# Modulated block: gated linear recurrence, S5 mixer and product-key expert layer

A Trainium2 kernel in raw Bass, and a series of changes to it. Each change is traced through the code, then its result is given.

The kernel runs a block over 1024 + 64 tokens: modulation, a convolution with a gated linear recurrence, an S5 state-space mixer, an output projection, and an expert layer that picks keys per head. Five engine programs run side by side on one SBUF `arena` whose word ranges are reused from stage to stage, so each reuse by another engine needs a semaphore between the old readers and the new writer. Up to the expert layer, PE fills the eight PSUM banks in the order of `plan`; `bank_full` counts filled banks, and `emptied["act"]` and `emptied["dve"]` count the banks each drainer has copied out. `bank_for` makes PE wait for the drain of the job eight places earlier, `filled` makes a drainer wait for its bank, and `stage_emptied` waits until every job up to the end of a stage is drained. On DVE, `link` raises `dve_chain` and waits for it, which orders one DVE instruction behind the previous one.

## The inputs

The reference program's inputs, by name, type and shape:

~~~text
x_prompt: float32 [1, 1024, 1024]
x_sample: float32 [1, 64, 1024]
cache_conv: float32 [1, 1, 3, 512]
state_lru: float32 [1, 1, 512]
state_s5_re: float32 [1, 1, 32, 64]
state_s5_im: float32 [1, 1, 32, 64]
c_prompt: float32 [1, 1024]
c_sample: float32 [1, 1024]
w_ada: float32 [1, 1024, 6144]
b_ada: float32 [1, 6144]
norm1: float32 [1, 1024]
norm2: float32 [1, 1024]
w_in: float32 [1, 1024, 1536]
conv_w: float32 [1, 4, 512]
conv_b: float32 [1, 512]
lru_wa: float32 [1, 8, 64, 64]
lru_ba: float32 [1, 512]
lru_wx: float32 [1, 8, 64, 64]
lru_bx: float32 [1, 512]
lru_lam: float32 [1, 512]
s5_a_re: float32 [1, 32, 64]
s5_a_im: float32 [1, 32, 64]
s5_log_dt: float32 [1, 32]
s5_b_re: float32 [1, 32, 64, 16]
s5_b_im: float32 [1, 32, 64, 16]
s5_c_re: float32 [1, 32, 16, 64]
s5_c_im: float32 [1, 32, 16, 64]
s5_d: float32 [1, 512]
s5_w_glu: float32 [1, 512, 512]
s5_b_glu: float32 [1, 512]
gn_lru: float32 [1, 512]
gn_s5: float32 [1, 512]
w_out: float32 [1, 1024, 1024]
peer_wq: float32 [1, 1024, 2048]
peer_keys: float32 [1, 8, 2, 128, 128]
peer_u: float32 [1, 16384, 1024]
peer_v: float32 [1, 16384, 1024]
norm_f: float32 [1024]
~~~

## The kernel

This version passes the check below. Parts that the changes do not touch are left out, as marked.

~~~python
from contextlib import ExitStack
import concourse.bass as bass
from concourse import mybir
F32 = mybir.dt.float32
F32R = mybir.dt.float32r
U32 = mybir.dt.uint32
ALU = mybir.AluOpType
ACT = mybir.ActivationFunctionType
AX = mybir.AxisListType
P = 128
DM = 1024
DK = DM // P
SEQ, DSEQ = 1024, 64
NT = SEQ + DSEQ
L = 8
NC, NCS = SEQ // L, DSEQ // L
DL = 512
ML = DL // P
DIN = 3 * DL
CW = 4
LRU_C = 8.0
G, GS, SP = 32, 16, 64
PAIRS = G // 2
HEADS, TOPK, NKEYS = 8, 16, 128
NTILE = 9
EPS = 1e-6
SLOTS = NC + 1 + NCS + 1
SFLAT = PAIRS * SLOTS
CHUNKS = [(0, 3, 384), (3, 3, 384), (6, 2, 320)]
TWO_PI = 6.283185307179586
MAGIC = 12582912.0
NEG = -3.0e38
NLINK = 18
PACK = {}
# ... lines 35 to 41 left out
NPACK = _at
ARENA = 49900
X0 = 0
XN = 9216
WADA = 9216
WIN = 18432
MROW, BROW = 30720, 36864
HT = 30720
XAP, XAS, GA = 9216, 13324, 13824
UT_, US_, U8_ = 0, 4096, 4608
XC, RG, IG, TG, HS = 39424, 22784, 27136, 31488, 35840
YL = 40192
OC, XR, TMP, RT, UG, TT, K0 = 9216, 18432, 18240, 22848, 26944, 31296, 35392
VV, MD, EE = 13824, K0, 0
YT_, YS_, Y8_ = 0, 4096, 4608
GYT, YS5, WGLU, WOUT, X1, MT, SQ = 9216, 13568, 17920, 19968, 28160, 37376, 0
XN2, H2T = 0, 9216
G1B = 46852
JUNK0, BBW, PWW, PWR, DDG, SEL = 43008, 45000, 45512, 45800, 46056, 46568
TMP256 = 44544
IALL, PICK, WQ, KEYS, QT, SB, WK = 17920, 21376, 27136, 31232, 33280, 35456, 37760
CAND, CW2, D1, D0, JUNK3 = 38016, 40320, 42624, 44928, 38400
PIX, PB, QB, CB, ITR = 8704, 22016, 26112, 30208, 46592
HHI, HLO, UR, UH, VR, VH, CBD, WR, WH, YB = 0, H2T, 17920, 19968, 22016, 26112, 30208, 32384, 36736, 41088
XL, NF, JUNK4 = 0, 10240, 12288
def trunk(nc, A, O):
    with ExitStack() as ctx:
        def sb(name, shape, dt=F32):
            return ctx.enter_context(nc.sbuf_tensor(name, shape, dt))
        def sem(name):
            return ctx.enter_context(nc.semaphore(name))
        base = nc.sbuf_base
        base += -base % 32
        arena = sb("arena", [P, ARENA])
        def placed(name, off, n):
            return nc.alloc_sbuf_tensor_at(name, [P, n], F32, offset=base + 4 * off)
# ... lines 78 to 81 left out
        def rounded(name, off, n):
            return nc.alloc_sbuf_tensor_at(name, [P, n], F32R, offset=base + 4 * off)
# ... lines 84 to 101 left out
        ps = [ctx.enter_context(nc.psum_tensor(f"ps{i}", [P, 512], F32)) for i in range(8)]
        coef = nc.dram_tensor("coef_dram", (64, P, 17, 2, 64), F32, kind="Internal").ap()
        x1d = nc.dram_tensor("x1_dram", (P, 9216), F32, kind="Internal").ap()
        def ar(off, n, parts=P):
            return arena[0:parts, off:off + n]
        def seg(buf, off, n, parts=P):
            return buf[0:parts, off:off + n]
        def par(name, parts=P):
            return prm[0:parts, PACK[name][0]:PACK[name][1]]
        ddg = ar(DDG, DL, GS)
# ... lines 112 to 127 left out
        def iall(a, n, t0, nt, h):
            v = ar(IALL + 1152 * a + P * t0, P * nt, n).rearrange("p (t j) -> p t j", t=nt)
            return v[:, :, bass.ds(TOPK * h, TOPK)]
        S = {}
        def s(name):
            if name not in S:
                S[name] = sem(name)
            return S[name]
        plan, where = [], {}
        def jobs(stage, n, who):
            for i in range(n):
                where[stage, i] = len(plan)
                plan.append(who(i) if callable(who) else who)
        jobs("mod", 12, "dve")
        jobs("modT", 1, "act")
        jobs("g1", 4, "act")
        jobs("h1T", 24, lambda i: "act" if i % 2 else "dve")
        jobs("z", 24, lambda i: "dve" if i < 12 else "act")
        jobs("us", 9, "act")
        jobs("gate", 24, "act")
        jobs("k0", 8, "act")
        jobs("rt", 8, "act")
        jobs("ug", 11, "act")
        jobs("v", 16, "dve")
        jobs("y", 16, "act")
        jobs("gyT", 12, "dve")
        jobs("glu", 12, "act")
        jobs("rms", 1, "dve")
        jobs("mix", 36, "dve")
        jobs("h2T", 24, lambda i: "act" if i % 2 else "dve")
        n_stage = {}
        for (stage, i) in where:
            n_stage[stage] = max(n_stage.get(stage, 0), i + 1)
        emptied = {"act": s("banks_emptied_by_act"), "dve": s("banks_emptied_by_dve")}
        bank_full = s("bank_full")
        def empties(upto, e):
            return sum(p == e for p in plan[:upto])
        def bank_for(pe, stage, i):
            j = where[stage, i]
            if j >= 8:
                pe.wait_ge(emptied[plan[j - 8]], empties(j - 7, plan[j - 8]))
            return ps[j % 8]
        def filled(eng, stage, i):
            j = where[stage, i]
            eng.wait_ge(bank_full, j + 1)
            return ps[j % 8]
        def stage_emptied(eng, stage, n=None):
            upto = where[stage, (n or n_stage[stage]) - 1] + 1
            for e in ("act", "dve"):
                if empties(upto, e):
                    eng.wait_ge(emptied[e], empties(upto, e))
        block = ctx.enter_context(nc.Block())
        def group(q, e):
            return 8 * (q // 2) + 2 * e + q % 2
        def cols(t):
            return (t * P, P) if t < 8 else (SEQ, DSEQ)
        def modulated(eng, who, stage, dst, sc, sh):
            for j in range(8):
                for q in range(3):
                    if plan[where[stage, 3 * j + q]] != who:
                        continue
                    b = filled(eng, stage, 3 * j + q)
                    width, g = (512, 0) if q < 2 else (DSEQ, 1)
                    at = NT * j + 512 * q
                    out = dst[:, at:at + width] if dst is h2_buf else ar(dst + at, width)
                    if who == "act":
                        nc.scalar.activation(out, b[:, 0:width], ACT.Identity, bias=mcol[:, sh + j, g:g + 1],
                                scale=sc[:, j, g:g + 1]).then_inc(emptied["act"], 1)
                    else:
                        nc.vector.tensor_scalar(out, b[:, 0:width], sc[:, j, g:g + 1], mcol[:, sh + j, g:g + 1],
                                                ALU.mult, ALU.add).then_inc(emptied["dve"], 1)
        @block.sync
        def _(sp):
            def load(dst, src, name, n=16):
                sp.dma_start(dst, src).then_inc(s(name), n)
# ... lines 203 to 206 left out
            for n in range(12):
                if n >= 2:
                    sp.wait_ge(bank_full, where["mod", n - 2] + 1)
                load(ar(WADA + 4096 * (n % 2), 4096).rearrange("p (k n) -> p k n", k=8),
                     wv[:, :, 512 * n:512 * n + 512], f"w_ada_in{n % 2}")
# ... lines 212 to 256 left out
            def store_block(b, buf):
                sp.wait_ge(s("c_moved"), 16 * b + 16)
                sp.dma_start(coef[:, :, bass.ds(b, 1), :, :].rearrange("g p b e n -> p g (b e n)"),
                             ar(CB + 8192 * buf, 8192).rearrange("p (g n) -> p g n", g=64)).then_inc(
                    s(f"coef_out{buf}"), 16)
# ... lines 262 to 269 left out
            sp.wait_ge(s("coef_out1"), 16 * 8)
            def load_experts(t, u, first, second=False):
                for e in range(0 if first else 2):
                    sp.wait_ge(s("s_bank_full"), 6 * t - 3 + 3 * e)
                    load(seg(u_in_buf, 1024 * e, 1024), A["ut"][bass.ds(2 * t + e, 1)].rearrange("t p n -> (t p) n"),
                         f"u_in{e}")
                if not first:
                    sp.wait_ge(s("w_weighed"), 6 * t)
                load(seg(c_in_buf, 0, 2176), coef[bass.ds(t, 1)].rearrange("t p b e n -> (t p) (b e n)"), "c_in")
                if not (first or second):
                    sp.wait_ge(s("v_bank_full"), 24 * (t - 1))
                load(seg(v_in_buf, 2048 * u, 2048), A["vt"][bass.ds(t, 1)].rearrange("t p n -> (t p) n"), f"v_in{u}")
# ... lines 282 to 298 left out
        def _(pool):
            nc.gpsimd.memset(ident[:, :], 0.0).then_inc(s("ident_zero"), 1)
            nc.gpsimd.memset(ones[:, :], 1.0).then_inc(s("const_ready"), 1)
            nc.gpsimd.iota(iota[:, :], [[1, P]], base=0, channel_multiplier=0,
                           allow_small_or_imprecise_dtypes=True).then_inc(s("const_ready"), 1)
            pool.wait_ge(s("ident_zero"), 1)
            nc.gpsimd.affine_select(out=ident[:, :], in_=ident[:, :], compare_op=ALU.not_equal, fill=1.0, base=0,
                                    pattern=[[-1, P]], channel_multiplier=1).then_inc(s("const_ready"), 1)
            pool.wait_ge(s("const_ready"), 3)
            for r in range(2):
                nc.gpsimd.tensor_copy(sel[:, r, :], ident[0:2, r:r + 1].to_broadcast([2, P])).then_inc(
                    s("const_ready"), 1)
            def decode(h):
                cnt = [0]
                def lk(ins):
                    cnt[0] += 1
                    ins.then_inc(s("decode_chain"), 1)
                    pool.wait_ge(s("decode_chain"), 11 * h + cnt[0])
# ... lines 317 to 348 left out
            with pool.Fori(0, HEADS) as h:
                decode(h)
            def onehots(b, first):
                nc.gpsimd.tensor_copy(ar(PIX, 64), ar(ITR, NT)[:, bass.ds(64 * b, 64)]).then_inc(s("i1_here"), 1)
                pool.wait_ge(s("i1_here"), b + 1)
                for g in range(0, 8, 2):
                    if not (first and g < 4):
                        pool.wait_ge(s("c_full"), 8 * b + g - 3)
                    nc.gpsimd.tensor_tensor(ar(PIX + 64 + g, 1), ar(PIX, 1), ar(PIX, 1), ALU.add)
                    for j in range(8):
                        last = nc.gpsimd.tensor_scalar(ar(PB + 1024 * (g % 4) + P * j, P), iota[:, :],
                                                       ar(PIX + 8 * g + j, 1), None, ALU.is_equal)
                    last.then_inc(s("p_ready"), 1)
                pool.wait_ge(s("p_ready"), 4 * b + 4)
            def u_rest(t):
                for e in range(2):
                    o = 1024 * e
                    pool.wait_ge(s(f"u_hi_ready{e}"), t + 1)
                    nc.gpsimd.tensor_tensor(u_lo[:, o:o + 1024], seg(u_in_buf, o, 1024), u_hi[:, o:o + 1024].bitcast(F32),
                                            ALU.subtract).then_inc(s(f"u_lo_ready{e}"), 1)
# ... lines 369 to 376 left out
            def v_rest(u, i):
                o = 2048 * u
                pool.wait_ge(s(f"v_hi_ready{u}"), i + 1)
                nc.gpsimd.tensor_tensor(v_lo[:, o:o + 2048], seg(v_in_buf, o, 2048), v_hi[:, o:o + 2048].bitcast(F32),
                                        ALU.subtract).then_inc(s(f"v_lo_ready{u}"), 1)
# ... lines 382 to 389 left out
        def _(pe):
            mm = nc.tensor.matmul
            full = lambda ins: ins.then_inc(bank_full, 1)
            pe.wait_ge(s("csil_ready"), 1)
            cs = csil[:, :].rearrange("p (k s) -> p k s", s=2)
# ... lines 395 to 411 left out
            def turn(stage, nd, src, srcs):
                for j in range(nd):
                    for q in range(3):
                        b = bank_for(pe, stage, 3 * j + q)
                        if q < 2:
                            for t in range(4):
                                last = nc.tensor.transpose(b[:, P * t:P * t + P], src(4 * q + t, j), ident[:, :])
                        else:
                            last = nc.tensor.transpose(b[:, 0:DSEQ], srcs(j), ident[0:DSEQ, 0:DSEQ])
                        full(last)
# ... lines 422 to 434 left out
            for t in range(NTILE):
                b = bank_for(pe, "us", t)
                c0, n = cols(t)
                for k in range(8):
                    last = mm(b[0:n, :], h[:, k, c0:c0 + n], w[:, k, 1024:1536], start=k == 0, stop=k == 7)
                full(last)
            for m in range(ML):
                pe.wait_ge(s("xc_ready"), 2 * (m + 1))
                for gate, name in enumerate(("wa", "wx")):
                    for q in range(3):
                        b = bank_for(pe, "gate", 6 * m + 3 * gate + q)
                        width = CHUNKS[q][2]
                        full(mm(b[:, 0:width], par(name)[:, P * m:P * m + P],
                                ar(XC + NT * m + 384 * q, width), start=True, stop=True))
            pe.wait_ge(s("oc_ready"), 1)
            oc = [ar(OC + 2304 * r, 2304).rearrange("p (a n) -> p a n", a=PAIRS) for r in range(2)]
            for q in range(8):
                b = bank_for(pe, "k0", q)
                for e in range(4):
                    g = group(q, e)
                    lo, pair = 64 * (g % 2), g // 2
                    for r in range(2):
                        last = mm(b[0:GS, P * e:P * e + P],
                                  bb[lo:lo + 64, r, GS * pair:GS * pair + GS], oc[r][lo:lo + 64, pair, 0:P],
                                  start=r == 0, stop=r == 1)
                full(last)
            pe.wait_ge(s("xr_ready"), 1)
            for q in range(8):
                b = bank_for(pe, "rt", q)
                for n in range(4):
                    pair, r = (4 * q + n) // 2, n % 2
                    last = nc.tensor.transpose(b[:, P * n:P * n + P], ar(XR + 2048 * r + P * pair, P), ident[:, :])
                full(last)
            stage_emptied(pe, "us")
            pe.wait_ge(s("u8_in"), 16 * L)
            uv = ar(UT_, 4096).rearrange("p (g n) -> p g n", g=G)
            u8 = ar(U8_, 4096, NCS).rearrange("p (g n) -> p g n", g=G)
            for q in range(11):
                b = bank_for(pe, "ug", q)
                for n, g in enumerate(range(3 * q, min(3 * q + 3, G))):
                    nc.tensor.transpose(b[:, 136 * n:136 * n + P], uv[:, g], ident[:, :])
                    last = nc.tensor.transpose(b[:, 136 * n + P:136 * n + 136], u8[:, g], ident[0:NCS, 0:NCS])
                full(last)
            stage_emptied(pe, "ug")
            rt = ar(RT, 4096).rearrange("p (a r n) -> p a r n", a=PAIRS, r=2)
            ug = ar(UG, 4352).rearrange("p (g n) -> p g n", g=G)
            for a in range(PAIRS):
                b = bank_for(pe, "v", a)
                for e in range(2):
                    for r in range(2):
                        last = mm(b[64 * e:64 * e + 64, 136 * r:136 * r + 136], rt[:, a, r, 64 * e:64 * e + 64],
                                  ug[:, 2 * a + e, :], start=True, stop=True)
                full(last)
            pe.wait_ge(s("toeplitz_in"), 16 * L)
            pe.wait_ge(s("state_ready"), 1)
            tt = ar(TT, 4096).rearrange("p (g n) -> p g n", g=G)
            st = [ar(VV + SFLAT * r, SFLAT).rearrange("p (a n) -> p a n", a=PAIRS) for r in range(2)]
            for q in range(16):
                b = bank_for(pe, "y", q)
# ... lines 494 to 541 left out
            pe.wait_ge(s("keys_in"), 16)
            def head(hd, hb, i, first=False):
                pe.wait_ge(s("kbuf_ready"), hd + 1)
                pe.wait_ge(s(f"wq_in{hb}"), 16 * i + 16)
# ... lines 546 to 577 left out
            pe.wait_ge(s("picksT_moved"), 9)
            def coef_block(b, first):
                for g in range(8):
                    if g % 2 == 0:
                        pe.wait_ge(s("p_ready"), 4 * b + g // 2 + 1)
                    pe.wait_ge(s("q_ready"), 8 * b + g + 1)
                    if not (first and g < 4):
                        pe.wait_ge(s("c_moved"), 16 * b + 2 * g - 6)
                    for j in range(8):
                        bank = ps[2 * (g % 4) + j // 4]
                        last = mm(bank[:, P * (j % 4):P * (j % 4) + P], ar(PB + 1024 * (g % 4) + P * j, P),
                                  ar(QB + 1024 * (g % 4) + P * j, P), start=True, stop=True)
                    last.then_inc(s("c_full"), 1)
# ... lines 591 to 597 left out
            parts = ((0, 0), (0, 1), (1, 0))
            def scores(t, u, first=False):
                ph = [v[:, :].rearrange("p (k n) -> p k n", k=8) for v in (h_hi, h_lo)]
                for e in range(2):
                    w = [v[:, 1024 * e:1024 * e + 1024].rearrange("p (k n) -> p k n", k=8) for v in (u_hi, u_lo)]
                    pe.wait_ge(s(f"u_lo_ready{e}"), t + 1)
                    for q, (k0, nk, width) in enumerate(CHUNKS):
# ... lines 605 to 612 left out
                        last.then_inc(s("s_bank_full"), 1)
            def values(t, u, i, first=False):
                pe.wait_ge(s(f"v_lo_ready{u}"), i + 1)
                pe.wait_ge(s("w_lo_ready"), 6 * t + 6)
# ... lines 617 to 649 left out
        def _(act):
            av = nc.scalar.activation
            done = lambda ins: ins.then_inc(emptied["act"], 1)
            act.wait_ge(s("params_in"), 32)
            av(csil[:, :], par("cT"), ACT.Sigmoid).then_inc(s("csig_ready"), 1)
            av(s5c[:, 0, :], par("ldt"), ACT.Exp).then_inc(s("s5_dt_ready"), 1)
            act.wait_ge(s("s5_lrdt_ready"), 1)
            av(s5c[:, 3, :], s5c[:, 1, :], ACT.Exp).then_inc(s("s5_mag_ready"), 1)
            av(s5c[:, 4, :], s5c[:, 1, :], ACT.Exp, scale=float(L)).then_inc(s("s5_mag_ready"), 1)
            act.wait_ge(s("lam_abs_ready"), 1)
            av(lrc[:, 4:8], lrc[:, 0:4], ACT.Exp, scale=-1.0).then_inc(s("lam_exp_ready"), 1)
            act.wait_ge(s("lam_w_ready"), 1)
            av(lrc[:, 12:16], lrc[:, 8:12], ACT.Ln).then_inc(s("lam_ln_ready"), 1)
# ... lines 663 to 701 left out
            for m in range(ML):
                for gate, (dst, bias) in enumerate(((RG, "ba"), (IG, "bx"))):
                    for q in range(3):
                        b = filled(act, "gate", 6 * m + 3 * gate + q)
                        width = CHUNKS[q][2]
                        last = av(ar(dst + NT * m + 384 * q, width), b[:, 0:width], ACT.Sigmoid,
                                  bias=par(bias)[:, m:m + 1])
                        done(last)
            act.wait_ge(s("lam_ready"), 1)
            act.wait_ge(emptied["act"], empties(where["gate", 23] + 1, "act"))
            for m in range(ML):
                av(ar(TG + NT * m, NT), ar(RG + NT * m, NT), ACT.Tanh, scale=lrc[:, 20 + m:21 + m]).then_inc(
                    s("tanh_ready"), 1)
            act.wait_ge(s("tanh_ready"), 4)
            for m in range(ML):
                av(ar(RG + NT * m, NT), ar(RG + NT * m, NT), ACT.Exp, scale=lrc[:, 16 + m:17 + m]).then_inc(
                    s("decay_ready"), 1)
            act.wait_ge(s("ratio_ready"), 1)
            av(ar(TG, 4352), ar(TG, 4352), ACT.Sqrt, scale=2.0).then_inc(s("root_ready"), 1)
            act.wait_ge(s("yl_ready"), 1)
            for q in range(8):
                b = filled(act, "k0", q)
                k0 = group(q, 0)
                done(nc.scalar.copy(ar(K0, 4096, GS).rearrange("p (g n) -> p g n", g=G)[:, k0:k0 + 7:2, :],
                                    b[0:GS, :].rearrange("p (g n) -> p g n", g=4)))
            for q in range(8):
                b = filled(act, "rt", q)
                done(nc.scalar.copy(ar(RT + 512 * q, 512), b[:, :]))
            for q in range(11):
                b = filled(act, "ug", q)
                n = 136 * (min(3 * q + 3, G) - 3 * q)
                done(nc.scalar.copy(ar(UG + 408 * q, n), b[:, 0:n]))
            for q in range(16):
                b = filled(act, "y", q)
                base, n = ((YT_, NC), (Y8_, NCS))[q // 8]
                out = ar(base, 4096, n).rearrange("p (k g i) -> p k g i", k=L, g=G)
                for e in range(4):
                    last = av(out[:, :, group(q % 8, e), :], b[0:n, P * e:P * e + P].rearrange("p (k i) -> p k i", k=L),
                              ACT.Gelu_apprx_tanh)
                done(last)
            for m in range(ML):
                for q, (k0, nk, width) in enumerate(CHUNKS):
                    b = filled(act, "glu", 3 * m + q)
                    done(av(ar(YS5 + NT * m + P * k0, width), b[:, 0:width], ACT.Sigmoid, bias=par("bglu")[:, m:m + 1]))
            act.wait_ge(s("yl_ready"), 1)
            stage_emptied(act, "gyT")
            av(ar(SQ, 4352), ar(YL, 4352), ACT.Square).then_inc(s("sq_ready"), 1)
            act.wait_ge(s("ys5_ready"), 1)
            av(ar(SQ + 4352, 4352), ar(YS5, 4352), ACT.Square).then_inc(s("sq_ready"), 1)
# ... lines 751 to 756 left out
                if t:
                    act.wait_ge(s("ssq3"), t)
                else:
                    act.wait_ge(s("ssq1"), NTILE)
                av(ar(JUNK3, 1024, n), ar(X1 + 1024 * t, 1024, n), ACT.Square, accum_out=rms3[0:n, t:t + 1]).then_inc(
                    s("ssq3"), 1)
            act.wait_ge(s("ms3_ready"), 2)
            av(rms3[:, 20:28], rms3[:, 10:18], ACT.Sqrt).then_inc(s("rt3_ready"), 1)
            av(rms3[0:DSEQ, 28:29], rms3[0:DSEQ, 18:19], ACT.Sqrt).then_inc(s("rt3_ready"), 1)
            act.wait_ge(s("a2_ready"), 1)
            modulated(act, "act", "h2T", h2_buf, a2, 24)
            act.wait_ge(s("keys_in"), 16)
            def head_moves(h, first):
                if not first:
                    act.wait_ge(s("s_full"), 2 * h)
                nc.scalar.copy(ar(WK, 256), ar(KEYS, 2048)[:, bass.ds(256 * h, 256)]).then_inc(s("kbuf_ready"), 1)
                for c in range(2):
                    act.wait_ge(s("q_full"), 2 * h + c + 1)
                    for q in range(3):
                        width = CHUNKS[q][2]
                        last = nc.scalar.copy(ar(QT + NT * c + 384 * q, width), ps[q][:, 0:width])
                    last.then_inc(s("q_moved"), 1)
                    act.wait_ge(s("s_full"), 2 * h + c + 1)
                    if not first:
                        act.wait_ge(s("scores_read"), 2 * h + c - 1)
                    for half in range(2):
                        nc.scalar.copy(ar(SB + 1152 * c + 512 * half, 512), ps[3 + half][:, :])
                    nc.scalar.copy(ar(SB + 1152 * c + 1024, P, DSEQ), ps[5][0:DSEQ, 0:P]).then_inc(s("s_moved"), 1)
            def softmax_exp(h):
                act.wait_ge(s("softmax_in"), h + 1)
                av(smx[:, 0:8, :], smx[:, 0:8, :], ACT.Exp)
                av(smx[0:DSEQ, 8, :], smx[0:DSEQ, 8, :], ACT.Exp).then_inc(s("softmax_exp"), 1)
            stage_emptied(act, "h2T")
            nc.scalar.copy(h_hi[:, :], seg(h2_buf, 0, 8704)).then_inc(s("h_split"), 1)
            head_moves(0, True)
            with act.Fori(1, HEADS) as h:
                head_moves(h, False)
                softmax_exp(h - 1)
            softmax_exp(HEADS - 1)
            for a in range(3):
                for q in range(3):
                    act.wait_ge(s("picksT_full"), 3 * a + q + 1)
                    width = (512, 512, DSEQ)[q]
                    nc.scalar.copy(ar(ITR + NT * a + 512 * q, width), ps[(3 * a + q) % 8][:, 0:width]).then_inc(
                        s("picksT_moved"), 1)
            def u_first(t):
                for e in range(2):
                    act.wait_ge(s(f"u_in{e}"), 16 * t + 16)
                    nc.scalar.copy(u_hi[:, 1024 * e:1024 * e + 1024], seg(u_in_buf, 1024 * e, 1024)).then_inc(
                        s(f"u_hi_ready{e}"), 1)
            def move_block(b, buf, first):
                if not first:
                    act.wait_ge(s(f"coef_out{buf}"), 8 * (b - buf))
                out = ar(CB + 8192 * buf, 8192).rearrange("p (i n) -> p n i", n=64)
                for g in range(8):
                    act.wait_ge(s("c_full"), 8 * b + g + 1)
                    for half in range(2):
                        n0 = 8 * g + 4 * half
                        nc.scalar.copy(out[:, n0:n0 + 4, :],
                                       ps[2 * (g % 4) + half][:, :].rearrange("p (n i) -> p n i", n=4)).then_inc(
                            s("c_moved"), 1)
# ... lines 818 to 824 left out
            def v_first(u, i):
                act.wait_ge(s(f"v_in{u}"), 16 * i + 16)
                nc.scalar.copy(v_hi[:, 2048 * u:2048 * u + 2048], seg(v_in_buf, 2048 * u, 2048)).then_inc(
                    s(f"v_hi_ready{u}"), 1)
            def gelus(t, u, first):
                if not first:
                    act.wait_ge(s("v_bank_full"), 24 * (t - 1))
                for j in range(7):
# ... lines 833 to 837 left out
                    if j > 0:
                        k0, nk, width = CHUNKS[(j - 1) % 3]
                        o = 2176 * u + NT * ((j - 1) // 3) + P * k0
                        act.wait_ge(s("w_weighed"), 6 * t + j)
                        nc.scalar.copy(w_hi[:, o:o + width], seg(w_in_buf, o, width)).then_inc(s("w_hi_ready"), 1)
            act.wait_ge(s("coef_out0"), 16 * 9)
            act.wait_ge(s("coef_out1"), 16 * 8)
# ... lines 845 to 869 left out
        def _(dve):
            V = nc.vector
            chain = [0]
            def link(ins):
                chain[0] += 1
                ins.then_inc(s("dve_chain"), 1)
                dve.wait_ge(s("dve_chain"), chain[0])
            def tt(o, a, b, op):
                return V.tensor_tensor(o, a, b, op)
            def ts(o, a, x, y, op0, op1=None):
                return V.tensor_scalar(o, a, x, y, op0, op1) if op1 is not None else V.tensor_scalar(o, a, x, None, op0)
            done = lambda ins: ins.then_inc(emptied["dve"], 1)
            C = lambda i: s5c[:, i, :]
            dve.wait_ge(s("csig_ready"), 1)
            tt(csil[:, :], csil[:, :], par("cT"), ALU.mult).then_inc(s("csil_ready"), 1)
            dve.wait_ge(s("s5_dt_ready"), 1)
            tt(C(1), C(0), par("are"), ALU.mult).then_inc(s("s5_lrdt_ready"), 1)
            link(tt(C(2), C(0), par("aim"), ALU.mult))
            link(ts(lrc[:, 16:20], par("lam"), -1.0, None, ALU.mult))
            tt(lrc[:, 0:4], par("lam"), lrc[:, 16:20], ALU.max).then_inc(s("lam_abs_ready"), 1)
            dve.wait_ge(s("lam_exp_ready"), 1)
            ts(lrc[:, 8:12], lrc[:, 4:8], 1.0, None, ALU.add).then_inc(s("lam_w_ready"), 1)
# ... lines 892 to 936 left out
            def b3(v, shape):
                return v.unsqueeze(2).to_broadcast(shape)
            def cmul(o_re, o_im, a_re, a_im, b_re, b_im, t1, neg=False, flag=None):
                tt(o_re, a_re, b_re, ALU.mult)
                link(tt(t1, a_im, b_im, ALU.mult))
                link(tt(o_re, o_re, t1, ALU.subtract))
                tt(o_im, a_im, b_re, ALU.mult)
                link(tt(t1, a_re, b_im, ALU.mult))
                if neg:
                    last = V.scalar_tensor_tensor(out=o_im, in0=o_im, scalar=-1.0, in1=t1, op0=ALU.mult,
                                                  op1=ALU.subtract)
                else:
                    last = tt(o_im, o_im, t1, ALU.add)
                if flag:
                    last.then_inc(s(flag), 1)
                    dve.wait_ge(s(flag), 1)
                else:
                    link(last)
# ... lines 955 to 975 left out
            def one_plus(dst, sc0, norm, name):
                link(ts(dst[:, :, :], mcol[:, sc0:sc0 + 8, :], 1.0, None, ALU.add))
                tt(dst[:, :, :], dst[:, :, :], par(norm).unsqueeze(2).to_broadcast([P, 8, 2]), ALU.mult).then_inc(
                    s(name), 1)
            one_plus(a1, 8, "norm1", "a1_ready")
            one_plus(a2, 32, "norm2", "a2_ready")
            dve.wait_ge(s("ssq1"), NTILE)
            def rnorm(src, mid, root, n8, ns, width, ms, rt):
                ts(mid[:, 0:n8], src[:, 0:n8], 1.0 / width, EPS, ALU.mult, ALU.add).then_inc(s(ms), 1)
                ts(mid[0:DSEQ, n8:n8 + ns], src[0:DSEQ, n8:n8 + ns], 1.0 / width, EPS, ALU.mult, ALU.add).then_inc(
                    s(ms), 1)
                dve.wait_ge(s(rt), 2)
                link(V.reciprocal(root[:, 0:n8], root[:, 0:n8]))
                link(V.reciprocal(root[0:DSEQ, n8:n8 + ns], root[0:DSEQ, n8:n8 + ns]))
# ... lines 990 to 1011 left out
            for m in range(ML):
                for dst, src, n in ((XC + NT * m, XAP + 1027 * m, SEQ), (XC + NT * m + SEQ, XAS + 67 * m, DSEQ)):
                    w = par("conv_w")
                    link(ts(ar(dst, n), ar(src + 3, n), w[:, 4 * m + 3:4 * m + 4], par("conv_b")[:, m:m + 1],
                            ALU.mult, ALU.add))
                    for k in range(3):
                        last = V.scalar_tensor_tensor(out=ar(dst, n), in0=ar(src + k, n),
                                                      scalar=w[:, 4 * m + k:4 * m + k + 1], in1=ar(dst, n),
                                                      op0=ALU.mult, op1=ALU.add)
                        if k < 2:
                            link(last)
                    last.then_inc(s("xc_ready"), 1)
            dve.wait_ge(s("states_out"), 16 * 8)
            dve.wait_ge(bank_full, where["us", 8] + 1)
            sh4 = [P, PAIRS, 9, GS]
            f4 = lambda off, k: ar(off, PAIRS * k * GS).rearrange("p (a k i) -> p a k i", a=PAIRS, k=k)
            dup = lambda v, k: q3(v).unsqueeze(2).to_broadcast([P, PAIRS, k, GS])
            pb = lambda v, k: v.unsqueeze(3).to_broadcast([P, PAIRS, k, GS])
            cmul(f4(OC, 9), f4(OC + 2304, 9), dup(par("cre"), 9), dup(par("cim"), 9), pb(pw[:, 0], 9), pb(pw[:, 1], 9),
                 f4(XR, 9), neg=True, flag="oc_ready")
            dve.wait_ge(s("xc_ready"), 8)
            stage_emptied(dve, "gate")
            link(tt(ar(IG, 4352), ar(IG, 4352), ar(XC, 4352), ALU.mult))
            cmul(f4(XR, 8), f4(XR + 2048, 8), dup(bb[:, 0, :], 8), dup(bb[:, 1, :], 8), pb(pwr[:, 0], 8),
                 pb(pwr[:, 1], 8), f4(YL, 8), flag="xr_ready")
            dve.wait_ge(s("tanh_ready"), 4)
            link(ts(ar(HS, 4352), ar(TG, 4352), 1.0, None, ALU.add))
            link(V.reciprocal(ar(HS, 4352), ar(HS, 4352)))
            tt(ar(TG, 4352), ar(TG, 4352), ar(HS, 4352), ALU.mult).then_inc(s("ratio_ready"), 1)
            dve.wait_ge(s("root_ready"), 1)
            link(tt(ar(IG, 4352), ar(IG, 4352), ar(TG, 4352), ALU.mult))
            dve.wait_ge(s("decay_ready"), 4)
            for m in range(ML):
                o = NT * m
                V.tensor_tensor_scan(ar(HS + o, SEQ), ar(RG + o, SEQ), ar(IG + o, SEQ), 0.0, ALU.mult, ALU.add)
                link(V.tensor_tensor_scan(ar(HS + o + SEQ, DSEQ), ar(RG + o + SEQ, DSEQ), ar(IG + o + SEQ, DSEQ),
                                          par("h0")[:, m:m + 1], ALU.mult, ALU.add))
                V.tensor_copy(fin[:, 64 + m:65 + m], ar(HS + o + SEQ - 1, 1))
                last = V.tensor_copy(fin[:, 68 + m:69 + m], ar(HS + o + NT - 1, 1))
                if m == ML - 1:
                    last.then_inc(s("fin_ready"), 1)
                tk = lambda off, n: ar(off, n).rearrange("p (c k) -> p k c", k=L)
                ct = lambda off, n: ar(off, n).rearrange("p (k c) -> p k c", k=L)
                tt(ct(YL + o, SEQ), tk(HS + o, SEQ), tk(GA + o, SEQ), ALU.mult)
                last = tt(ct(YL + o + SEQ, DSEQ), tk(HS + o + SEQ, DSEQ), tk(GA + o + SEQ, DSEQ), ALU.mult)
            last.then_inc(s("yl_ready"), 1)
            dve.wait_ge(s("yl_ready"), 1)
            V.memset(ar(TT, 4096), 0.0).then_inc(s("t_zeroed"), 1)
            stage_emptied(dve, "k0")
            dd = ddg.rearrange("p (g i) -> p g i", g=G)
            link(tt(dd, dd, ident[0:GS, 0:GS].unsqueeze(1).to_broadcast([GS, G, GS]), ALU.mult))
            kb = ar(K0, 4096, GS).rearrange("p (g n) -> p g n", g=G)[:, :, 0:GS]
            tt(kb, kb, dd, ALU.add).then_inc(s("k0_ready"), 1)
            stage_emptied(dve, "ug")
            E = [ar(EE + SFLAT * r, SFLAT).rearrange("p (a n) -> p a n", a=PAIRS) for r in range(2)]
            for r, v, c in ((0, 1.0, 14), (1, 0.0, 12)):
                link(V.memset(E[r][:, :, 0:1], v))
                link(V.tensor_copy(E[r][:, :, 1], C(c)))
            for m in (1, 2, 4, 8, 16, 32, 64):
                shp = [P, PAIRS, m]
                cmul(E[0][:, :, m + 1:2 * m + 1], E[1][:, :, m + 1:2 * m + 1], E[0][:, :, 1:m + 1],
                     E[1][:, :, 1:m + 1], E[0][:, :, m:m + 1].to_broadcast(shp), E[1][:, :, m:m + 1].to_broadcast(shp),
                     ar(TMP, PAIRS * m).rearrange("p (a m) -> p a m", m=m))
            for r in range(2):
                link(V.tensor_copy(E[r][:, :, NC + 1:SLOTS], E[r][:, :, 0:NCS + 1]))
            dve.wait_ge(s("toeplitz_in"), 16 * L)
            md = ar(MD, SFLAT).rearrange("p (a n) -> p a n", a=PAIRS)
            link(V.tensor_copy(md, C(4).unsqueeze(2).to_broadcast([P, PAIRS, SLOTS])))
            link(V.memset(md[:, :, 0:1], 0.0))
            link(V.memset(md[:, :, NC + 1:NC + 2], 0.0))
            vs = [ar(VV + SFLAT * r, SFLAT).rearrange("p (a n) -> p a n", a=PAIRS) for r in range(2)]
            stage_emptied(dve, "rt")
            for a in range(PAIRS):
                b = filled(dve, "v", a)
                for r in range(2):
                    V.tensor_copy(vs[r][:, a, 1:NC + 1], b[:, 136 * r:136 * r + P])
# ... lines 1088 to 1134 left out
            for t in range(NTILE):
                n, g = cols(t)[1], t // 8
                for nh in range(2):
# ... lines 1138 to 1141 left out
                    done(ts(m0, b[0:n, :], rl, None, ALU.mult))
                    dve.wait_ge(emptied["dve"], empties(where["mix", 4 * t + 2 * nh] + 1, "dve"))
                    b = filled(dve, "mix", 4 * t + 2 * nh + 1)
                    done(V.scalar_tensor_tensor(out=m0, in0=b[0:n, :], scalar=rs, in1=m0, op0=ALU.mult, op1=ALU.add))
                    dve.wait_ge(emptied["dve"], empties(where["mix", 4 * t + 2 * nh + 1] + 1, "dve"))
                    link(tt(m0, m0, ar(G1B + 1024 * g + 512 * nh, 512, n), ALU.mult))
                    last = tt(m1, m1, m0, ALU.add)
# ... lines 1149 to 1160 left out
            dve.wait_ge(s("x1_out"), 32)
            def head_picks(h, first=False):
                cnt = [0]
                def lk(ins):
                    cnt[0] += 1
                    ins.then_inc(s("pick_chain"), 1)
                    dve.wait_ge(s("pick_chain"), NLINK * h + cnt[0])
# ... lines 1168 to 1196 left out
                for n, t0, nt in ((P, 0, 8), (DSEQ, 8, 1)):
                    v = smx[0:n, t0:t0 + nt, :]
                    last = tt(v, v, mx1[0:n, t0:t0 + nt, :].to_broadcast([n, nt, TOPK]), ALU.subtract)
                last.then_inc(s("softmax_in"), 1)
                if not first:
                    dve.wait_ge(s("decoded"), h)
# ... lines 1203 to 1216 left out
                last.then_inc(s("positions_ready"), 1)
                dve.wait_ge(s("softmax_exp"), h + 1)
                for n, t0, nt in ((P, 0, 8), (DSEQ, 8, 1)):
                    last = V.tensor_reduce(mx1[0:n, t0:t0 + nt, :].rearrange("p t o -> p (t o)"),
# ... lines 1221 to 1238 left out
            dve.wait_ge(s("picksT_moved"), 9)
            def gated_onehots(b, first):
                for g in range(8):
                    if not (first and g < 4):
# ... lines 1243 to 1252 left out
            def itc(a, b, n):
                return ar(ITR + NT * a, NT)[:, bass.ds(64 * b + n, 1)]
# ... lines 1255 to 1264 left out
            def weigh(t, u):
                for j in range(7):
# ... lines 1267 to 1275 left out
                    if j > 0:
# ... lines 1277 to 1279 left out
                        tt(w_lo[:, o:o + width], seg(w_in_buf, o, width), w_hi[:, o:o + width].bitcast(F32),
                           ALU.subtract).then_inc(s("w_lo_ready"), 1)
            def add_up(t, first):
                if not first:
                    dve.wait_ge(s("y_added"), 24 * t)
                for d in range(8):
                    for q, (k0, nk, width) in enumerate(CHUNKS):
                        j = 3 * d + q
                        dve.wait_ge(s("v_bank_full"), 24 * t + j + 1)
                        y = seg(y_sum_buf, NT * d + P * k0, width)
                        tt(y, ps[4 + j % 4][:, 0:width], y, ALU.add).then_inc(s("y_added"), 1)
# ... lines 1291 to 1322 left out
_ROWS = {"pack": (P, NPACK), "b_ada": (2, 6 * DM), "ddiag": (GS, DL), "w_ada": (DM, 6 * DM), "xp": (P, L, DM),
         "xs": (DSEQ, DM), "w_in": (DM, DIN), "w_glu": (DL, DL), "w_out": (DM, DM), "keys": (P, 2048),
         "wq": (HEADS, P, 2048), "ut": (P, P, DM), "vt": (64, P, 2048), "norm_f": (P, DM)}
_OUTS = {"yp": (P, L, DM), "ys": (DSEQ, DM), "conv_p": (P, ML, 3), "conv_s": (P, ML, 3), "fin": (P, 72)}
def kernel(**inputs):
# ... lines 1328 to 1331 left out
    def chan(a):
        return a.reshape(a.shape[0], -1, P).transpose(2, 1, 0)
    def pairs(a):
        a = a.reshape((PAIRS, 2, SP) + a.shape[2:])
        return np.moveaxis(a, 0, 2).reshape((P, PAIRS) + a.shape[3:])
    def heads(a):
        out = np.zeros((P, ML, P), a.dtype)
        for h in range(8):
            o = 64 * (h % 2)
            out[o:o + 64, h // 2, o:o + 64] = a[h]
        return out
# ... lines 1343 to 1370 left out
    for name, shape in _ROWS.items():
        arrays[f"in_{name}"] = np.ascontiguousarray(data[name])
        assert arrays[f"in_{name}"].shape == shape, (name, arrays[f"in_{name}"].shape)
        A[name] = nc.dram_tensor(f"in_{name}", shape, F32, kind="ExternalInput").ap()
    for name, shape in _OUTS.items():
        O[name] = nc.dram_tensor(f"out_{name}", shape, F32, kind="ExternalOutput").ap()
# ... lines 1377 to 1382 left out
    def s5(o):
        return f[:, o:o + 16].reshape(2, SP, PAIRS).transpose(2, 0, 1).reshape(1, 1, G, SP)
# ... lines 1385 to 1388 left out
~~~

## The check

Each version is built for the chip and then run in the instruction-level simulator with its race detector on. The run must end, and the outputs must be finite and agree with the reference within bounds. A version can fail by a data race (a PSUM bank conflict among them), a semaphore race, a deadlock, NaN or inf, wrong values, a read of memory that it has not written, or a refusal by the build. The simulator fills memory that was never written with NaN and refuses most reads of bytes that still belong to an earlier tile.

## Change 1, to the kernel above

~~~diff
--- before.py
+++ after.py
@@ -1039,7 +1039,8 @@
             link(V.reciprocal(ar(HS, 4352), ar(HS, 4352)))
             tt(ar(TG, 4352), ar(TG, 4352), ar(HS, 4352), ALU.mult).then_inc(s("ratio_ready"), 1)
             dve.wait_ge(s("root_ready"), 1)
-            link(tt(ar(IG, 4352), ar(IG, 4352), ar(TG, 4352), ALU.mult))
+            tt(ar(IG, 4352), ar(IG, 4352), ar(TG, 4352), ALU.mult).then_inc(s("input_ready"), 1)
+            dve.wait_ge(s("input_ready"), 1)
             dve.wait_ge(s("decay_ready"), 4)
             for m in range(ML):
                 o = NT * m
@@ -1071,7 +1072,7 @@
                 shp = [P, PAIRS, m]
                 cmul(E[0][:, :, m + 1:2 * m + 1], E[1][:, :, m + 1:2 * m + 1], E[0][:, :, 1:m + 1],
                      E[1][:, :, 1:m + 1], E[0][:, :, m:m + 1].to_broadcast(shp), E[1][:, :, m:m + 1].to_broadcast(shp),
-                     ar(TMP, PAIRS * m).rearrange("p (a m) -> p a m", m=m))
+                     ar(VV, PAIRS * m).rearrange("p (a m) -> p a m", m=m))
             for r in range(2):
                 link(V.tensor_copy(E[r][:, :, NC + 1:SLOTS], E[r][:, :, 0:NCS + 1]))
             dve.wait_ge(s("toeplitz_in"), 16 * L)
~~~

The change marks the end of the IG by TG product with a new semaphore `input_ready` in place of `link`, and moves the scratch of the power-doubling `cmul` from `TMP` to `VV`. Two things are to be checked: whether every read of `GA` has finished when the scratch is written at `VV`, and whether every scratch read has finished when the `vs` copies write `VV`.

`GA` starts at 13824 and holds 4 × 1088 = 4352 words. The scratch `ar(VV, PAIRS * m)` starts at the same 13824 and takes at most 16 × 64 = 1024 words. The printed readers of `GA` are the two `YL` products of each `m`, eight in all, and the eighth carries `.then_inc(s("yl_ready"), 1)`. DVE passes `dve.wait_ge(s("yl_ready"), 1)` before the `TT` memset and the doubling loop. The Trainium skill's PSUM page calls the VectorE queue strict FIFO, so the seven earlier products are behind that wait too. No read of `GA` is open when the scratch is written.

In these `cmul` calls `neg` is False and `flag` is None, so the last scratch read is `tt(o_im, o_im, t1, ALU.add)` inside `link(last)`. DVE waits for it in each of the seven rounds. The `vs` copies come after the rounds and after further links, so the scratch is dead by then.

`input_ready` is raised once and awaited once at 1, which keeps the scans behind the `IG` product exactly as `link` did.

Verdict: it passes the check.

Result: the version passed the check.

## Change 2, on top of change 1

This one passes the check and is taken as given; some later changes start from it.

~~~diff
--- before.py
+++ after.py
@@ -51,14 +51,14 @@
 UT_, US_, U8_ = 0, 4096, 4608
 XC, RG, IG, TG, HS = 39424, 22784, 27136, 31488, 35840
 YL = 40192
-OC, XR, TMP, RT, UG, TT, K0 = 9216, 18432, 18240, 22848, 26944, 31296, 35392
+OC, XR, TMP, RT, UG, TT, K0 = 9216, 18432, 18240, 22848, 26944, 35840, 31488
 VV, MD, EE = 13824, K0, 0
 YT_, YS_, Y8_ = 0, 4096, 4608
 GYT, YS5, WGLU, WOUT, X1, MT, SQ = 9216, 13568, 17920, 19968, 28160, 37376, 0
 XN2, H2T = 0, 9216
 G1B = 46852
 JUNK0, BBW, PWW, PWR, DDG, SEL = 43008, 45000, 45512, 45800, 46056, 46568
-TMP256 = 44544
+TMP256, TMP1152 = 44544, 43776
 IALL, PICK, WQ, KEYS, QT, SB, WK = 17920, 21376, 27136, 31232, 33280, 35456, 37760
 CAND, CW2, D1, D0, JUNK3 = 38016, 40320, 42624, 44928, 38400
 PIX, PB, QB, CB, ITR = 8704, 22016, 26112, 30208, 46592
@@ -146,8 +146,8 @@
         jobs("us", 9, "act")
         jobs("gate", 24, "act")
         jobs("k0", 8, "act")
+        jobs("ug", 11, "act")
         jobs("rt", 8, "act")
-        jobs("ug", 11, "act")
         jobs("v", 16, "dve")
         jobs("y", 16, "act")
         jobs("gyT", 12, "dve")
@@ -446,7 +446,7 @@
                         width = CHUNKS[q][2]
                         full(mm(b[:, 0:width], par(name)[:, P * m:P * m + P],
                                 ar(XC + NT * m + 384 * q, width), start=True, stop=True))
-            pe.wait_ge(s("oc_ready"), 1)
+            pe.wait_ge(s("oc_ready1"), 1)
             oc = [ar(OC + 2304 * r, 2304).rearrange("p (a n) -> p a n", a=PAIRS) for r in range(2)]
             for q in range(8):
                 b = bank_for(pe, "k0", q)
@@ -458,13 +458,6 @@
                                   bb[lo:lo + 64, r, GS * pair:GS * pair + GS], oc[r][lo:lo + 64, pair, 0:P],
                                   start=r == 0, stop=r == 1)
                 full(last)
-            pe.wait_ge(s("xr_ready"), 1)
-            for q in range(8):
-                b = bank_for(pe, "rt", q)
-                for n in range(4):
-                    pair, r = (4 * q + n) // 2, n % 2
-                    last = nc.tensor.transpose(b[:, P * n:P * n + P], ar(XR + 2048 * r + P * pair, P), ident[:, :])
-                full(last)
             stage_emptied(pe, "us")
             pe.wait_ge(s("u8_in"), 16 * L)
             uv = ar(UT_, 4096).rearrange("p (g n) -> p g n", g=G)
@@ -475,7 +468,14 @@
                     nc.tensor.transpose(b[:, 136 * n:136 * n + P], uv[:, g], ident[:, :])
                     last = nc.tensor.transpose(b[:, 136 * n + P:136 * n + 136], u8[:, g], ident[0:NCS, 0:NCS])
                 full(last)
-            stage_emptied(pe, "ug")
+            pe.wait_ge(s("xr_ready"), 1)
+            for q in range(8):
+                b = bank_for(pe, "rt", q)
+                for n in range(4):
+                    pair, r = (4 * q + n) // 2, n % 2
+                    last = nc.tensor.transpose(b[:, P * n:P * n + P], ar(XR + 2048 * r + P * pair, P), ident[:, :])
+                full(last)
+            stage_emptied(pe, "rt")
             rt = ar(RT, 4096).rearrange("p (a r n) -> p a r n", a=PAIRS, r=2)
             ug = ar(UG, 4352).rearrange("p (g n) -> p g n", g=G)
             for a in range(PAIRS):
@@ -724,13 +724,14 @@
                 k0 = group(q, 0)
                 done(nc.scalar.copy(ar(K0, 4096, GS).rearrange("p (g n) -> p g n", g=G)[:, k0:k0 + 7:2, :],
                                     b[0:GS, :].rearrange("p (g n) -> p g n", g=4)))
-            for q in range(8):
-                b = filled(act, "rt", q)
-                done(nc.scalar.copy(ar(RT + 512 * q, 512), b[:, :]))
+            act.wait_ge(s("yl_ready"), 1)
             for q in range(11):
                 b = filled(act, "ug", q)
                 n = 136 * (min(3 * q + 3, G) - 3 * q)
                 done(nc.scalar.copy(ar(UG + 408 * q, n), b[:, 0:n]))
+            for q in range(8):
+                b = filled(act, "rt", q)
+                done(nc.scalar.copy(ar(RT + 512 * q, 512), b[:, :]))
             for q in range(16):
                 b = filled(act, "y", q)
                 base, n = ((YT_, NC), (Y8_, NCS))[q // 8]
@@ -1022,18 +1023,22 @@
                             link(last)
                     last.then_inc(s("xc_ready"), 1)
             dve.wait_ge(s("states_out"), 16 * 8)
-            dve.wait_ge(bank_full, where["us", 8] + 1)
             sh4 = [P, PAIRS, 9, GS]
             f4 = lambda off, k: ar(off, PAIRS * k * GS).rearrange("p (a k i) -> p a k i", a=PAIRS, k=k)
             dup = lambda v, k: q3(v).unsqueeze(2).to_broadcast([P, PAIRS, k, GS])
             pb = lambda v, k: v.unsqueeze(3).to_broadcast([P, PAIRS, k, GS])
-            cmul(f4(OC, 9), f4(OC + 2304, 9), dup(par("cre"), 9), dup(par("cim"), 9), pb(pw[:, 0], 9), pb(pw[:, 1], 9),
-                 f4(XR, 9), neg=True, flag="oc_ready")
+            for a in range(2):
+                h8 = slice(8 * a, 8 * a + 8)
+                cmul(f4(OC, 9)[:, h8], f4(OC + 2304, 9)[:, h8], dup(par("cre"), 9)[:, h8], dup(par("cim"), 9)[:, h8],
+                     pb(pw[:, 0], 9)[:, h8], pb(pw[:, 1], 9)[:, h8],
+                     ar(TMP1152, 1152).rearrange("p (a k i) -> p a k i", a=8, k=9), neg=True,
+                     flag=f"oc_ready{a}")
+            dve.wait_ge(bank_full, where["us", 8] + 1)
+            cmul(f4(XR, 8), f4(XR + 2048, 8), dup(bb[:, 0, :], 8), dup(bb[:, 1, :], 8), pb(pwr[:, 0], 8),
+                 pb(pwr[:, 1], 8), f4(HS, 8), flag="xr_ready")
             dve.wait_ge(s("xc_ready"), 8)
             stage_emptied(dve, "gate")
             link(tt(ar(IG, 4352), ar(IG, 4352), ar(XC, 4352), ALU.mult))
-            cmul(f4(XR, 8), f4(XR + 2048, 8), dup(bb[:, 0, :], 8), dup(bb[:, 1, :], 8), pb(pwr[:, 0], 8),
-                 pb(pwr[:, 1], 8), f4(YL, 8), flag="xr_ready")
             dve.wait_ge(s("tanh_ready"), 4)
             link(ts(ar(HS, 4352), ar(TG, 4352), 1.0, None, ALU.add))
             link(V.reciprocal(ar(HS, 4352), ar(HS, 4352)))
~~~

## Change 3, on top of change 2

~~~diff
--- before.py
+++ after.py
@@ -51,7 +51,7 @@
 UT_, US_, U8_ = 0, 4096, 4608
 XC, RG, IG, TG, HS = 39424, 22784, 27136, 31488, 35840
 YL = 40192
-OC, XR, TMP, RT, UG, TT, K0 = 9216, 18432, 18240, 22848, 26944, 35840, 31488
+OC, XR, TMP, RT, UG, TT, K0 = 9216, 18432, 18240, 22848, 26944, 31296, 35392
 VV, MD, EE = 13824, K0, 0
 YT_, YS_, Y8_ = 0, 4096, 4608
 GYT, YS5, WGLU, WOUT, X1, MT, SQ = 9216, 13568, 17920, 19968, 28160, 37376, 0
@@ -718,7 +718,7 @@
                     s("decay_ready"), 1)
             act.wait_ge(s("ratio_ready"), 1)
             av(ar(TG, 4352), ar(TG, 4352), ACT.Sqrt, scale=2.0).then_inc(s("root_ready"), 1)
-            act.wait_ge(s("yl_ready"), 1)
+            act.wait_ge(s("input_ready"), 1)
             for q in range(8):
                 b = filled(act, "k0", q)
                 k0 = group(q, 0)
~~~

The change returns `TT` and `K0` to 31296 and 35392, and lets ACT begin its `K0` copies after `input_ready` instead of `yl_ready`. Two things are to be checked: whether the memset of `TT` comes after the last use of the `IG` and `TG` words it covers, and whether `K0` shares no words with `HS` while the scans and `YL` products use it.

`TT` now covers 31296–35392, which is the last 192 words of `IG` and most of `TG`. ACT's last access to `TG` is the `Sqrt` that raises `root_ready`. DVE reads `TG` last in the product that raises `input_ready`, and reads `IG` last in the scans. `V.memset(ar(TT, 4096), 0.0)` stands behind `dve.wait_ge(s("yl_ready"), 1)`, and that increment follows the scans, so the memset meets no live word.

`K0` covers 35392–39488 and `HS` covers 35840–40192. For `q` = 0 ACT writes groups 0, 2, 4 and 6, 128 words each on 16 partitions; group 4 starts at 35392 + 512 = 35904, inside `HS`. ACT waits only for `input_ready` and a filled bank.

DVE, past the same `input_ready`, waits for `decay_ready` at 4 and starts the scan into `ar(HS + o, SEQ)`, words 35840–36864. The four `decay_ready` increments come from `Exp` instructions ahead of the `K0` copies, so they say nothing about those copies. Two engines write the same words with no order between them, and one loses its values.

Verdict: it fails with a data race.

Result: the version failed with a data race.

~~~text
RaceCondition: Single-core race (core 0)
WRITE(arena) without proper synchronization with prior op WRITE(arena) which is Activation instruction #97, but this WRITE is only synchronized with Activation instructions through #96.
Prior Instruction I-4883 : ACT TensorCopy wait:S[bank_full]>=99 out=[dt.float32@arena_set+35392:[[49900, 16], [256, 4], [1, 128]]] in=[dt.float32@ps2_set:[[512, 16], [1, 512]]]  update:S[banks_emptied_by_act]++1
[cut]
~~~

## Change 4, on top of change 2

~~~diff
--- before.py
+++ after.py
@@ -52,7 +52,7 @@
 XC, RG, IG, TG, HS = 39424, 22784, 27136, 31488, 35840
 YL = 40192
 OC, XR, TMP, RT, UG, TT, K0 = 9216, 18432, 18240, 22848, 26944, 35840, 31488
-VV, MD, EE = 13824, K0, 0
+VV, MD, EE = 13824, K0, OC
 YT_, YS_, Y8_ = 0, 4096, 4608
 GYT, YS5, WGLU, WOUT, X1, MT, SQ = 9216, 13568, 17920, 19968, 28160, 37376, 0
 XN2, H2T = 0, 9216
@@ -146,8 +146,8 @@
         jobs("us", 9, "act")
         jobs("gate", 24, "act")
         jobs("k0", 8, "act")
+        jobs("rt", 8, "act")
         jobs("ug", 11, "act")
-        jobs("rt", 8, "act")
         jobs("v", 16, "dve")
         jobs("y", 16, "act")
         jobs("gyT", 12, "dve")
@@ -458,6 +458,13 @@
                                   bb[lo:lo + 64, r, GS * pair:GS * pair + GS], oc[r][lo:lo + 64, pair, 0:P],
                                   start=r == 0, stop=r == 1)
                 full(last)
+            pe.wait_ge(s("xr_ready"), 1)
+            for q in range(8):
+                b = bank_for(pe, "rt", q)
+                for n in range(4):
+                    pair, r = (4 * q + n) // 2, n % 2
+                    last = nc.tensor.transpose(b[:, P * n:P * n + P], ar(XR + 2048 * r + P * pair, P), ident[:, :])
+                full(last)
             stage_emptied(pe, "us")
             pe.wait_ge(s("u8_in"), 16 * L)
             uv = ar(UT_, 4096).rearrange("p (g n) -> p g n", g=G)
@@ -468,14 +475,7 @@
                     nc.tensor.transpose(b[:, 136 * n:136 * n + P], uv[:, g], ident[:, :])
                     last = nc.tensor.transpose(b[:, 136 * n + P:136 * n + 136], u8[:, g], ident[0:NCS, 0:NCS])
                 full(last)
-            pe.wait_ge(s("xr_ready"), 1)
-            for q in range(8):
-                b = bank_for(pe, "rt", q)
-                for n in range(4):
-                    pair, r = (4 * q + n) // 2, n % 2
-                    last = nc.tensor.transpose(b[:, P * n:P * n + P], ar(XR + 2048 * r + P * pair, P), ident[:, :])
-                full(last)
-            stage_emptied(pe, "rt")
+            stage_emptied(pe, "ug")
             rt = ar(RT, 4096).rearrange("p (a r n) -> p a r n", a=PAIRS, r=2)
             ug = ar(UG, 4352).rearrange("p (g n) -> p g n", g=G)
             for a in range(PAIRS):
@@ -718,13 +718,16 @@
                     s("decay_ready"), 1)
             act.wait_ge(s("ratio_ready"), 1)
             av(ar(TG, 4352), ar(TG, 4352), ACT.Sqrt, scale=2.0).then_inc(s("root_ready"), 1)
-            act.wait_ge(s("yl_ready"), 1)
+            act.wait_ge(s("input_ready"), 1)
             for q in range(8):
                 b = filled(act, "k0", q)
                 k0 = group(q, 0)
                 done(nc.scalar.copy(ar(K0, 4096, GS).rearrange("p (g n) -> p g n", g=G)[:, k0:k0 + 7:2, :],
                                     b[0:GS, :].rearrange("p (g n) -> p g n", g=4)))
             act.wait_ge(s("yl_ready"), 1)
+            for q in range(8):
+                b = filled(act, "rt", q)
+                done(nc.scalar.copy(ar(RT + 512 * q, 512), b[:, :]))
             for q in range(11):
                 b = filled(act, "ug", q)
                 n = 136 * (min(3 * q + 3, G) - 3 * q)
~~~

The change sets `EE` to `OC`, puts `rt` before `ug` in `jobs` and PE, adds an `rt` copy loop ahead of ACT's `ug` loop, and starts the `K0` copies after `input_ready`. Two things are to be checked: whether ACT empties and counts each bank exactly once in `plan` order, and whether `OC` has no reader left when `E` is written over it.

`plan` now holds `rt` at 106–113 and `ug` at 114–124. ACT's drains reach 70 after `k0`, 78 after the added `rt` loop and 89 after `ug`. The old loop, `b = filled(act, "rt", q)` with `ar(RT + 512 * q, 512)`, still stands after the `ug` loop. Its bank waits were met long before, so it runs again over the same job numbers and raises the count to 97.

PE passes `stage_emptied(pe, "ug")` at 89 and starts `v`, reading `rt[:, a, r, 64 * e:64 * e + 64]` from `RT`. The repeated copy for `q` = 0 is increment 90 and rewrites the first 512 words of `RT`. Nothing orders it against PE's read, so the two race. It also stores foreign data, since the bank of job 106 by then holds job 122, a `ug` bank, or already job 130 of `v`. The surplus lets `y` job 149, which waits for 90, pass with no `y` bank drained, but the `v` read comes earlier.

`E` takes 4416 of `OC`'s 4608 words. The `k0` matmuls that read `oc` are finished by `stage_emptied(dve, "k0")`, so they are not what breaks.

Verdict: it fails with a data race.

Result: the version failed with a data race.

~~~text
RaceCondition: Single-core race (core 0)
READ(arena) without proper synchronization with prior op WRITE(arena) which is Activation instruction #124, but this READ is only synchronized with Activation instructions through #123.
Prior Instruction I-4938 : ACT TensorCopy wait:S[bank_full]>=107 out=[dt.float32@arena_set+22848:[[49900, 128], [1, 512]]] in=[dt.float32@ps2_set:[[512, 128], [1, 512]]]  update:S[banks_emptied_by_act]++1
Current Instruction I-1573 :  PE Matmult wait:S[banks_emptied_by_act]>=82 out=[dt.float32@ps5_set:[[512, 64], [1, 136]]] in=[dt.float32@arena_set+26944:[[49900, 128], [1, 136]], dt.float32@arena_set+22848:[[49900, 128], [1, 64]]] start_tensor_calc=True stop_tensor_calc=True tile_size=(128, 64) tile_position=(0, 0) 
~~~

## Change 5, on top of change 2

~~~diff
--- before.py
+++ after.py
@@ -718,7 +718,7 @@
                     s("decay_ready"), 1)
             act.wait_ge(s("ratio_ready"), 1)
             av(ar(TG, 4352), ar(TG, 4352), ACT.Sqrt, scale=2.0).then_inc(s("root_ready"), 1)
-            act.wait_ge(s("yl_ready"), 1)
+            act.wait_ge(s("input_ready"), 1)
             for q in range(8):
                 b = filled(act, "k0", q)
                 k0 = group(q, 0)
@@ -729,9 +729,6 @@
                 b = filled(act, "ug", q)
                 n = 136 * (min(3 * q + 3, G) - 3 * q)
                 done(nc.scalar.copy(ar(UG + 408 * q, n), b[:, 0:n]))
-            for q in range(8):
-                b = filled(act, "rt", q)
-                done(nc.scalar.copy(ar(RT + 512 * q, 512), b[:, :]))
             for q in range(16):
                 b = filled(act, "y", q)
                 base, n = ((YT_, NC), (Y8_, NCS))[q // 8]
@@ -1068,7 +1065,6 @@
             link(tt(dd, dd, ident[0:GS, 0:GS].unsqueeze(1).to_broadcast([GS, G, GS]), ALU.mult))
             kb = ar(K0, 4096, GS).rearrange("p (g n) -> p g n", g=G)[:, :, 0:GS]
             tt(kb, kb, dd, ALU.add).then_inc(s("k0_ready"), 1)
-            stage_emptied(dve, "ug")
             E = [ar(EE + SFLAT * r, SFLAT).rearrange("p (a n) -> p a n", a=PAIRS) for r in range(2)]
             for r, v, c in ((0, 1.0, 14), (1, 0.0, 12)):
                 link(V.memset(E[r][:, :, 0:1], v))
~~~

The change lets ACT begin its `K0` copies after `input_ready`, removes ACT's loop that copies the `rt` banks into `RT`, and removes DVE's wait on `ug` before `E` is built. Two things are to be checked: whether the `ug` transposes have finished reading `UT_` when `E` is written at `EE`, and whether `RT` is filled and `emptied["act"]` reaches the count PE awaits.

`EE` is 0 and `UT_` is 0. PE's `ug` stage transposes `uv[:, g]` from the 4096 words at `UT_`, and its first transpose reads words 0–127. DVE's first write to `E` is `V.memset(E[r][:, :, 0:1], v)`, which hits word 0 and every 138th word after it. Ahead of that memset DVE's last wait on PE or ACT is now `stage_emptied(dve, "k0")`, a count of 70 from ACT. That count proves that PE has finished the `k0` matmuls, but PE issues the `ug` transposes after them and nothing reports their reads to DVE. The memset and the first `ug` transpose are unordered on word 0, and a late transpose takes 1.0 in place of an input.

`RT` loses its only printed writer. ACT's count stops at 70 + 11 = 81, while `stage_emptied(pe, "rt")` asks for 89. ACT goes on to wait for a `y` bank, which PE fills only after `v`, so that circle would also close. The memset depends on neither count, so DVE reaches it regardless and the race is met first. `K0` at 31488–35584 stays clear of `HS`.

Verdict: it fails with a data race.

Result: the version failed with a data race.

~~~text
RaceCondition: Single-core race (core 0)
WRITE(arena) without proper synchronization with prior op READ(arena) which is PE instruction #573, but this WRITE is only synchronized with PE instructions through #572.
Prior Instruction I-1455 :  PE Matmult wait:S[banks_emptied_by_act]>=63 out=[dt.float32@ps2_set:[[512, 128], [1, 128]]] in=[dt.float32@ident_set:[[128, 128], [1, 128]], dt.float32@arena_set:[[49900, 128], [1, 128]]] start_tensor_calc=True stop_tensor_calc=True is_transpose=True tile_size=(128, 128) tile_position=(0, 0) 
Current Instruction I-5995 : DVE Memset out=[dt.float32@arena_set:[[49900, 128], [138, 16]]] mode=Const constant=1065353216  update:S[dve_chain]++1
~~~

## Change 6, to the kernel above

~~~diff
--- before.py
+++ after.py
@@ -766,11 +766,17 @@
             act.wait_ge(s("a2_ready"), 1)
             modulated(act, "act", "h2T", h2_buf, a2, 24)
             act.wait_ge(s("keys_in"), 16)
+            def softmax_exp(h):
+                act.wait_ge(s("softmax_in"), h + 1)
+                av(smx[:, 0:8, :], smx[:, 0:8, :], ACT.Exp)
+                av(smx[0:DSEQ, 8, :], smx[0:DSEQ, 8, :], ACT.Exp).then_inc(s("softmax_exp"), 1)
             def head_moves(h, first):
                 if not first:
                     act.wait_ge(s("s_full"), 2 * h)
                 nc.scalar.copy(ar(WK, 256), ar(KEYS, 2048)[:, bass.ds(256 * h, 256)]).then_inc(s("kbuf_ready"), 1)
                 for c in range(2):
+                    if c == 1 and not first:
+                        softmax_exp(h - 1)
                     act.wait_ge(s("q_full"), 2 * h + c + 1)
                     for q in range(3):
                         width = CHUNKS[q][2]
@@ -782,16 +788,11 @@
                     for half in range(2):
                         nc.scalar.copy(ar(SB + 1152 * c + 512 * half, 512), ps[3 + half][:, :])
                     nc.scalar.copy(ar(SB + 1152 * c + 1024, P, DSEQ), ps[5][0:DSEQ, 0:P]).then_inc(s("s_moved"), 1)
-            def softmax_exp(h):
-                act.wait_ge(s("softmax_in"), h + 1)
-                av(smx[:, 0:8, :], smx[:, 0:8, :], ACT.Exp)
-                av(smx[0:DSEQ, 8, :], smx[0:DSEQ, 8, :], ACT.Exp).then_inc(s("softmax_exp"), 1)
             stage_emptied(act, "h2T")
             nc.scalar.copy(h_hi[:, :], seg(h2_buf, 0, 8704)).then_inc(s("h_split"), 1)
             head_moves(0, True)
             with act.Fori(1, HEADS) as h:
                 head_moves(h, False)
-                softmax_exp(h - 1)
             softmax_exp(HEADS - 1)
             for a in range(3):
                 for q in range(3):
~~~

The change moves `softmax_exp(h - 1)` from the end of each ACT loop iteration into `head_moves`, ahead of the second half's moves, leaving the last head's call after the loop. Two things are to be checked: whether `softmax_in` can reach the awaited count without any ACT step placed after that wait, and whether each head's `smx` is exponentiated exactly once before DVE reads or rewrites it.

For `softmax_exp(h - 1)` ACT waits for `softmax_in` at `h`. The increment number `h` comes from `head_picks(h - 1)`, once the subtraction of `mx1` is done on that head's `smx`. Both score halves of head `h - 1` are moved to `SB` in the previous `head_moves` call, where `s_moved` reaches 2`h`, ahead of the new wait. The steps now placed behind the wait move the second half of head `h`, which the softmax of head `h - 1` does not take in: it goes over the `SB` words of head `h - 1`'s second half, after a wait for `scores_read` at 2`h`. In `head_picks` the wait on `softmax_exp` stands after the `softmax_in` increment, so DVE does not hold back the signal ACT needs.

`head_moves(0, True)` makes no call, because `not first` is false. Iterations 1 to 7 call once each, at `c == 1`, for heads 0 to 6, and the line after the loop serves head 7. That gives eight increments of `softmax_exp`. DVE waits for `h + 1` before it leaves head `h`, so it cannot reach the next head's subtraction while `smx` still awaits its `Exp`. Each head is exponentiated once, between its subtraction and DVE's next use.

Verdict: it passes the check.

Result: the version passed the check.
